# Output-projection operand split (high and low parts of M) moved into the sample SSM phase, with the SBUF layout rearranged for it

A Trainium2 kernel in raw Bass, reviewed for correctness before it was run.

## The reference

~~~python
import math
import jax, jax.numpy as jnp
from jax import lax
import numpy as np
D_MODEL = 1024
BATCH = 1
SEQ = 1024
DEPTH = 1
DEC_BATCH = 8
DEC_SEQ = 1
PAST_LEN = 1024
PAGE_SIZE = 128
HEAD_DIM = 64
N_HEADS = D_MODEL // HEAD_DIM
N_KV_HEADS = 4
ROT_DIM = HEAD_DIM // 4
ROPE_THETA = 500000.0
IDX_HEADS = 8
IDX_DIM = 64
TOPK_MAX = 256
Q_BLOCK = 128
SSM_HEAD_DIM = 64
SSM_HEADS = D_MODEL // SSM_HEAD_DIM
D_INNER = SSM_HEADS * SSM_HEAD_DIM
SSM_GROUPS = 4
D_STATE = 128
CONV_W = 4
CONV_DIM = D_INNER + 2 * SSM_GROUPS * D_STATE
SSD_CHUNK = 128
D_FF = 4 * D_MODEL
EPS = 1e-6
ATTN_W = N_HEADS * HEAD_DIM
KV_W = N_KV_HEADS * HEAD_DIM
IN_WIDTHS = (ATTN_W, KV_W, KV_W, IDX_HEADS * IDX_DIM, IDX_DIM, IDX_HEADS, D_INNER, CONV_DIM, SSM_HEADS, D_MODEL, D_MODEL)
D_IN_PROJ = ATTN_W + 2 * KV_W + IDX_HEADS * IDX_DIM + IDX_DIM + IDX_HEADS + D_INNER + CONV_DIM + SSM_HEADS + 2 * D_MODEL
kernel_name = "dsa_ssd_gated_hybrid_decode_step"
def _split(a, widths):
    idx = [int(i) for i in np.cumsum(np.array(widths))[:-1]]
    return jnp.split(a, idx, axis=-1)
def rmsnorm(x, w):
    xf = x.astype(jnp.float32)
    return xf * lax.rsqrt(jnp.mean(xf * xf, axis=-1, keepdims=True) + EPS) * w
def rope_partial(x, pos):
    half = ROT_DIM // 2
    inv = ROPE_THETA ** (-jnp.arange(half, dtype=jnp.float32) * 2.0 / ROT_DIM)
    ang = pos.astype(jnp.float32)[:, None] * inv[None, :]
    cos = jnp.cos(ang)[:, None, :]
    sin = jnp.sin(ang)[:, None, :]
    x1 = x[..., :half]
    x2 = x[..., half:ROT_DIM]
    return jnp.concatenate([x1 * cos - x2 * sin, x1 * sin + x2 * cos, x[..., ROT_DIM:]], axis=-1)
def sparse_attend(q, iq, iw, k, v, ik, q_pos, k_pos, topk):
    B, Tq = q.shape[0], q.shape[1]
    isc = jax.nn.relu(jnp.einsum('bthd,bsd->bths', iq, ik).astype(jnp.float32) * IDX_DIM ** -0.5)
    isc = jnp.einsum('bths,bth->bts', isc, iw.astype(jnp.float32))
    admissible = k_pos[None, :] <= q_pos[:, None]
    isc = jnp.where(admissible[None], isc, -jnp.inf)
    top_val, top_idx = lax.top_k(isc, topk)
    valid = jnp.isfinite(top_val)
    gather = jax.vmap(lambda a, i: a[i])
    kg = gather(k, top_idx)
    vg = gather(v, top_idx)
    qg = q.reshape(B, Tq, N_KV_HEADS, N_HEADS // N_KV_HEADS, HEAD_DIM)
    s = jnp.einsum('bthgd,btjhd->bthgj', qg, kg).astype(jnp.float32) * HEAD_DIM ** -0.5
    s = jnp.where(valid[:, :, None, None, :], s, -jnp.inf)
    p = jax.nn.softmax(s, axis=-1)
    o = jnp.einsum('bthgj,btjhd->bthgd', p.astype(vg.dtype), vg)
    return o.reshape(B, Tq, N_HEADS * HEAD_DIM)
def blocked_self_sparse_attention(q, iq, iw, k, v, ik, pos):
    B, T = q.shape[0], q.shape[1]
    nb = T // Q_BLOCK
    topk = min(TOPK_MAX, T // 4)
    def to_blocks(a):
        return jnp.swapaxes(a.reshape(B, nb, Q_BLOCK, *a.shape[2:]), 0, 1)
    def blk(args):
        qb, iqb, iwb, pb = args
        return sparse_attend(qb, iqb, iwb, k, v, ik, pb, pos, topk)
    out = lax.map(blk, (to_blocks(q), to_blocks(iq), to_blocks(iw), pos.reshape(nb, Q_BLOCK)))
    return jnp.swapaxes(out, 0, 1).reshape(B, T, N_HEADS * HEAD_DIM)
def causal_conv(u, prev, w, b):
    up = jnp.concatenate([prev.astype(u.dtype), u], axis=1)
    out = lax.conv_general_dilated(up, w[:, None, :].astype(u.dtype), (1,), 'VALID',
                                   dimension_numbers=('NWC', 'WIO', 'NWC'),
                                   feature_group_count=u.shape[-1])
    return jax.nn.silu(out + b), up[:, up.shape[1] - (CONV_W - 1):]
def ssd_scan(x, dt, a, bm, cm, s0, chunk):
    B, T, H, P = x.shape
    G, N = bm.shape[2], bm.shape[3]
    HG = H // G
    nc = T // chunk
    f32 = jnp.float32
    x = x.reshape(B, nc, chunk, G, HG, P).astype(f32)
    dt = dt.reshape(B, nc, chunk, G, HG).astype(f32)
    bm = bm.reshape(B, nc, chunk, G, N).astype(f32)
    cm = cm.reshape(B, nc, chunk, G, N).astype(f32)
    cs = jnp.cumsum(dt * a.reshape(G, HG).astype(f32), axis=2)
    seg = cs[:, :, :, None] - cs[:, :, None, :]
    mask = jnp.tril(jnp.ones((chunk, chunk), bool))[:, :, None, None]
    decay = jnp.exp(jnp.where(mask, seg, -jnp.inf))
    xdt = x * dt[..., None]
    cb = jnp.einsum('bcign,bcjgn->bcijg', cm, bm)
    y_diag = jnp.einsum('bcijg,bcijgh,bcjghp->bcighp', cb, decay, xdt)
    decay_end = jnp.exp(cs[:, :, -1:] - cs)
    st = jnp.einsum('bcjgn,bcjgh,bcjghp->bcghpn', bm, decay_end, xdt)
    chunk_decay = jnp.exp(cs[:, :, -1])
    def step(s, inp):
        dec, stc = inp
        return s * dec[..., None, None] + stc, s
    s_init = s0.astype(f32).reshape(B, G, HG, P, N)
    s_last, s_start = lax.scan(step, s_init, (jnp.moveaxis(chunk_decay, 1, 0), jnp.moveaxis(st, 1, 0)))
    s_start = jnp.moveaxis(s_start, 0, 1)
    y_off = jnp.einsum('bcign,bcghpn,bcigh->bcighp', cm, s_start, jnp.exp(cs))
    y = (y_diag + y_off).reshape(B, T, H, P)
    return y, s_last.reshape(B, H, P, N)
def gated_group_rmsnorm(y, z, w):
    g = (y * jax.nn.silu(z)).astype(jnp.float32)
    g = g.reshape(*y.shape[:-1], SSM_GROUPS, D_INNER // SSM_GROUPS)
    g = g * lax.rsqrt(jnp.mean(g * g, axis=-1, keepdims=True) + EPS)
    return g.reshape(y.shape) * w
def hybrid_layer(x, c, pos, past_kv, conv_prev, ssm_prev, w_ada, b_ada, norm1_w, w_in, conv_w, conv_b,
                 dt_bias, a_log, d_skip, ssm_norm_w, w_out, norm2_w, w_up, w_down):
    B, T, _ = x.shape
    mod = jax.nn.silu(c) @ w_ada + b_ada
    sh1, sc1, gt1, sh2, sc2, gt2 = [m[:, None, :] for m in jnp.split(mod, 6, axis=-1)]
    h = rmsnorm(x, norm1_w) * (1.0 + sc1) + sh1
    q, k, v, iq, ik, iw, z, xbc, dt, g_att, g_ssm = _split(h @ w_in, IN_WIDTHS)
    q = rope_partial(q.reshape(B, T, N_HEADS, HEAD_DIM), pos)
    k = rope_partial(k.reshape(B, T, N_KV_HEADS, HEAD_DIM), pos)
    v = v.reshape(B, T, N_KV_HEADS, HEAD_DIM)
    iq = rope_partial(iq.reshape(B, T, IDX_HEADS, IDX_DIM), pos)
    ik = rope_partial(ik[:, :, None, :], pos)[:, :, 0, :]
    iw = iw * IDX_HEADS ** -0.5
    if past_kv is None:
        att = blocked_self_sparse_attention(q, iq, iw, k, v, ik, pos)
    else:
        pk, pv, pik = past_kv
        kk = jnp.concatenate([pk.astype(k.dtype), k], axis=1)
        vv = jnp.concatenate([pv.astype(v.dtype), v], axis=1)
        ikk = jnp.concatenate([pik.astype(ik.dtype), ik], axis=1)
        L = kk.shape[1]
        att = sparse_attend(q, iq, iw, kk, vv, ikk, pos, jnp.arange(L), min(TOPK_MAX, L // 4))
    xbc, conv_new = causal_conv(xbc, conv_prev, conv_w, conv_b)
    xs, bm, cm = _split(xbc, (D_INNER, SSM_GROUPS * D_STATE, SSM_GROUPS * D_STATE))
    xs = xs.reshape(B, T, SSM_HEADS, SSM_HEAD_DIM)
    dt = jax.nn.softplus((dt + dt_bias).astype(jnp.float32))
    a = -jnp.exp(a_log.astype(jnp.float32))
    chunk = SSD_CHUNK if T % SSD_CHUNK == 0 else T
    y, ssm_new = ssd_scan(xs, dt, a, bm.reshape(B, T, SSM_GROUPS, D_STATE),
                          cm.reshape(B, T, SSM_GROUPS, D_STATE), ssm_prev, chunk)
    y = y + d_skip[:, None] * xs
    y = gated_group_rmsnorm(y.reshape(B, T, D_INNER), z, ssm_norm_w)
    merged = jax.nn.sigmoid(g_att) * att + jax.nn.sigmoid(g_ssm) * y
    x = x + gt1 * (merged @ w_out)
    h2 = rmsnorm(x, norm2_w) * (1.0 + sc2) + sh2
    x = x + gt2 * (jnp.square(jax.nn.relu(h2 @ w_up)) @ w_down)
    return x, (k, v, ik, conv_new, ssm_new)
def gather_pages(pool, page_table):
    g = pool[page_table]
    return g.reshape(g.shape[0], g.shape[1] * g.shape[2], *g.shape[3:])
def setup_inputs(seed: int = 0) -> dict:
    key = jax.random.key(seed)
    ks = jax.random.split(key, 32)
    n_pages = PAST_LEN // PAGE_SIZE
    n_phys = (5 * DEC_BATCH * n_pages) // 4
    def nrm(k, shape, s=1.0):
        return jax.random.normal(k, shape, jnp.float32) * s
    page_table = jax.random.permutation(ks[0], n_phys)[:DEC_BATCH * n_pages].reshape(DEC_BATCH, n_pages).astype(jnp.int32)
    dt0 = jnp.exp(jax.random.uniform(ks[1], (DEPTH, SSM_HEADS), jnp.float32, math.log(1e-3), math.log(1e-1)))
    return {
        "x_prompt": nrm(ks[2], (BATCH, SEQ, D_MODEL)),
        "x_sample": nrm(ks[3], (DEC_BATCH, DEC_SEQ, D_MODEL)),
        "cache_k": nrm(ks[4], (DEPTH, n_phys, PAGE_SIZE, N_KV_HEADS, HEAD_DIM)),
        "cache_v": nrm(ks[5], (DEPTH, n_phys, PAGE_SIZE, N_KV_HEADS, HEAD_DIM)),
        "cache_idx_k": nrm(ks[6], (DEPTH, n_phys, PAGE_SIZE, IDX_DIM)),
        "state_conv": nrm(ks[7], (DEPTH, DEC_BATCH, CONV_W - 1, CONV_DIM)),
        "state_ssm": nrm(ks[8], (DEPTH, DEC_BATCH, SSM_HEADS, SSM_HEAD_DIM, D_STATE), 0.5),
        "page_table": page_table,
        "c_prompt": nrm(ks[9], (BATCH, D_MODEL)),
        "c_sample": nrm(ks[10], (DEC_BATCH, D_MODEL)),
        "w_ada": nrm(ks[11], (DEPTH, D_MODEL, 6 * D_MODEL), D_MODEL ** -0.5),
        "b_ada": nrm(ks[12], (DEPTH, 6 * D_MODEL), 0.02),
        "norm1_w": 1.0 + nrm(ks[13], (DEPTH, D_MODEL), 0.02),
        "w_in": nrm(ks[14], (DEPTH, D_MODEL, D_IN_PROJ), D_MODEL ** -0.5),
        "conv_w": nrm(ks[15], (DEPTH, CONV_W, CONV_DIM), CONV_W ** -0.5),
        "conv_b": nrm(ks[16], (DEPTH, CONV_DIM), 0.02),
        "dt_bias": dt0 + jnp.log(-jnp.expm1(-dt0)),
        "a_log": jnp.log(jax.random.uniform(ks[17], (DEPTH, SSM_HEADS), jnp.float32, 1.0, 16.0)),
        "d_skip": 1.0 + nrm(ks[18], (DEPTH, SSM_HEADS), 0.02),
        "ssm_norm_w": 1.0 + nrm(ks[19], (DEPTH, D_INNER), 0.02),
        "w_out": nrm(ks[20], (DEPTH, D_MODEL, D_MODEL), D_MODEL ** -0.5),
        "norm2_w": 1.0 + nrm(ks[21], (DEPTH, D_MODEL), 0.02),
        "w_up": nrm(ks[22], (DEPTH, D_MODEL, D_FF), D_MODEL ** -0.5),
        "w_down": nrm(ks[23], (DEPTH, D_FF, D_MODEL), D_FF ** -0.5),
        "final_norm_w": 1.0 + nrm(ks[24], (D_MODEL,), 0.02),
    }
def reference(x_prompt, x_sample, cache_k, cache_v, cache_idx_k, state_conv, state_ssm, page_table,
              c_prompt, c_sample, w_ada, b_ada, norm1_w, w_in, conv_w, conv_b, dt_bias, a_log, d_skip,
              ssm_norm_w, w_out, norm2_w, w_up, w_down, final_norm_w):
    B, T = x_prompt.shape[0], x_prompt.shape[1]
    TS = x_sample.shape[1]
    past = page_table.shape[1] * cache_k.shape[2]
    pos_p = jnp.arange(T)
    pos_s = past + jnp.arange(TS)
    hp, hs = x_prompt, x_sample
    kp, vp, ikp, cvp, ssp = [], [], [], [], []
    ksm, vsm, iks, cvs, sss = [], [], [], [], []
    for l in range(DEPTH):
        lw = (w_ada[l], b_ada[l], norm1_w[l], w_in[l], conv_w[l], conv_b[l], dt_bias[l], a_log[l],
              d_skip[l], ssm_norm_w[l], w_out[l], norm2_w[l], w_up[l], w_down[l])
        conv0 = jnp.zeros((B, CONV_W - 1, CONV_DIM), x_prompt.dtype)
        ssm0 = jnp.zeros((B, SSM_HEADS, SSM_HEAD_DIM, D_STATE), jnp.float32)
        hp, (k1, v1, ik1, cv1, ss1) = hybrid_layer(hp, c_prompt, pos_p, None, conv0, ssm0, *lw)
        past_kv = (gather_pages(cache_k[l], page_table), gather_pages(cache_v[l], page_table),
                   gather_pages(cache_idx_k[l], page_table))
        hs, (k2, v2, ik2, cv2, ss2) = hybrid_layer(hs, c_sample, pos_s, past_kv, state_conv[l], state_ssm[l], *lw)
        kp.append(k1); vp.append(v1); ikp.append(ik1); cvp.append(cv1); ssp.append(ss1)
        ksm.append(k2); vsm.append(v2); iks.append(ik2); cvs.append(cv2); sss.append(ss2)
    y_prompt = rmsnorm(hp, final_norm_w)
    y_sample = rmsnorm(hs, final_norm_w)
    return (y_prompt, y_sample,
            jnp.stack(kp), jnp.stack(vp), jnp.stack(ikp), jnp.stack(cvp), jnp.stack(ssp),
            jnp.stack(ksm), jnp.stack(vsm), jnp.stack(iks), jnp.stack(cvs), jnp.stack(sss))
_drawn_inputs = setup_inputs
def setup_inputs(seed=0):
    import zlib
    import numpy as np
    out = dict(_drawn_inputs(seed))
    spreads = {}
    factors = {'d_skip': 36.677,
     'ssm_norm_w': 8.0,
     'norm2_w': 3.425,
     'final_norm_w': 2.745,
     'cache_k': 3.2,
     'cache_v': 3.204,
     'cache_idx_k': 3.546}
    for name, (base, spread) in spreads.items():
        noise = np.random.default_rng([zlib.crc32(name.encode()), seed]).standard_normal(out[name].shape)
        drawn = base * np.exp(spread * noise) if base else spread * noise
        out[name] = __import__('jax').numpy.asarray(drawn.astype(out[name].dtype))
    for name, factor in factors.items():
        out[name] = (out[name] * factor).astype(out[name].dtype)
    return out
~~~

## The kernel before

This version passed the check below.

Parts that the change does not touch are left out, as marked.

~~~python
from contextlib import ExitStack
import concourse.bass as bass
from concourse import mybir
from concourse.alu_op_type import AluOpType as ALU
F32 = mybir.dt.float32
F32R = mybir.dt.float32r
I32 = mybir.dt.int32
ACT = mybir.ActivationFunctionType
AX = mybir.AxisListType.X
P = 128
D = 1024
T = 1024
NB = 8
TT = T + NB
W3 = TT // 3
KT = D // P
NT = T // P
L = 1025
TOPK = 256
IDX_SCALE = 0.125
ATT_SCALE = 0.125
EPS = 1e-6
PICKED = -3.0e38
BARRED = -1.0e38
AWAY = -1.0e30
WIN = 7256
C_Q, C_K, C_IQ, C_IK, C_IW, C_Z, C_X, C_DT, C_G = 0, 1024, 1536, 2048, 2112, 2120, 3144, 5192, 5208
K_ID, K_ONE, K_HALF, K_LE, K_GT, K_DIAG, K_GE, K_COS, K_SIN = 0, 128, 256, 384, 512, 640, 768, 896, 896 + TT
K_SEL = K_SIN + TT
K_EXP = K_SEL + P
K_SH = K_EXP + 8 * P
K_BD = K_SH + 64
K_END = K_BD + 8
# ... lines 34 to 48 left out
def program(nc, x_prompt, x_sample, cache_k, cache_v, cache_idx_k, state_conv, state_ssm, page_table,
# ... lines 50 to 54 left out
    with ExitStack() as ctx:
        def sem(name):
            return ctx.enter_context(nc.semaphore(name))
        def sb(name, shape, dt=F32, where=ctx):
            return where.enter_context(nc.sbuf_tensor(name, shape, dt))
        d_x = nc.dram_tensor("scr_x", (KT, P, TT), F32).ap()
        d_q = nc.dram_tensor("scr_q", (KT, P, TT), F32).ap()
        d_z = nc.dram_tensor("scr_z", (KT, P, TT), F32).ap()
        d_g = nc.dram_tensor("scr_g", (2 * KT, P, TT), F32).ap()
        d_c = nc.dram_tensor("scr_c", (2 * KT, P, TT), F32).ap()
        pj = ctx.enter_context(nc.psum_tensor("pj", [P, 2, 3, 512], F32))
        px = ctx.enter_context(nc.psum_tensor("px", [P, 2, 512], F32))
# ... lines 67 to 121 left out
        PAIRS = ([("iq", n, False) for n in range(2)] + [("k", 0, False), ("v", 0, False), ("misc", 0, False)]
# ... lines 123 to 125 left out
        B_OUT = 2 * len(PAIRS)
        B_MLP = B_OUT + KT
        COL = {"iq": C_IQ, "k": C_K, "v": C_K + 256, "q": C_Q, "z": C_Z, "g": C_G, "x": C_X, "bc": C_X + D}
        N_ADA = 24
# ... lines 130 to 144 left out
        PAIR_AT = []
# ... lines 146 to 156 left out
        def split_block(pool, parts, kt, hs, link):
# ... lines 158 to 165 left out
            for n, (a, c0, c1) in enumerate(parts):
                ins = pool.tensor_tensor(wlo[:, hs, 0:kt, c0:c1], a, whi[:, hs, 0:kt, c0:c1].bitcast(F32), ALU.subtract)
                if n < len(parts) - 1:
                    ins.then_inc(s_part, 1)
# ... lines 170 to 174 left out
        parts_done = [0]
        def products(pe, hs, kt, ahi, alo):
            for n in range(3):
                c = slice(n * W3, n * W3 + W3)
                for k in range(kt):
                    for m, (w, a) in enumerate(((whi, ahi), (whi, alo), (wlo, ahi))):
                        ins = pe.matmul(pj[:, hs, n, 0:W3], w[:, hs, k], a[:, k, c],
                                        start=(k == 0 and m == 0), stop=(k == kt - 1 and m == 2))
            ins.then_inc(s_mm, 1)
        def first_products(pe, ahi, alo, ready):
            for k in range(KT):
                ready(k)
                for hs in range(2):
                    for n in range(3):
                        c = slice(n * W3, n * W3 + W3)
                        for m, (w, a) in enumerate(((whi, ahi), (whi, alo), (wlo, ahi))):
                            ins = pe.matmul(pj[:, hs, n, 0:W3], w[:, hs, k], a[:, k, c],
                                            start=(k == 0 and m == 0), stop=(k == KT - 1 and m == 2))
# ... lines 193 to 203 left out
        R = ExitStack()
        REGION = off(NT) + 2 * TT + 256 * (NT + 1)
        region = sb("region", [P, REGION], F32, R)
        xT = region[:, 0:KT * TT].rearrange("p (k t) -> p k t", k=KT)
        isc = region[:, 0:off(NT)]
# ... lines 209 to 215 left out
        with ExitStack() as A:
# ... lines 217 to 219 left out
            E = sb("E", [P, 2, TT], F32, A)
            ROT = sb("ROT", [P, TT], F32, A)
            O = sb("O", [P, 2, TT + 3], F32, A)
            cT = sb("cT", [P, KT, 9], F32, A)
            rows = sb("rows", [96, P], F32, A)
            rowb = sb("rowb", [64, P], F32, A)
            m8 = sb("m8", [P, 8], F32, A)
            dtx = sb("dtx", [P, 4, (NT + 1) * 16], F32, A)
            scn = E[0:24].rearrange("p a b -> p (a b)")[:, 0:2 * D]
            crow = ROT[0:9, 0:D]
            mod_rows = O[0:9, 0, 0:512]
            xin = O[:, :, 0:D]
            crst = E[0:11].rearrange("p a b -> p (a b)")[:, 0:2 * D]
        with ExitStack() as Bs:
            M = sb("M", [P, KT, TT], F32, Bs)
            gates = sb("gates", [P, 2, KT, NB], F32, Bs)
            k_hh = [w[:].rearrange("p u k n -> p u (k n)") for w in (whi, wlo)]
            k_lo = sb("k_lo", [P, 2, T], F32R, Bs)
            with ExitStack() as B1:
                xb = sb("xb", [P, 2, 16, P], F32, B1)
                zc, gc = (raw[:, s].rearrange("p (s k t) -> p s k t", s=2, k=KT) for s in range(2))
                dtc = sb("dtc", [P, 2, 16], F32, B1)
                dac = sb("dac", [P, 2, 16], F32, B1)
                ex = sb("ex", [P, 48], F32, B1)
                xdt = sb("xdt", [P, 16, 64], F32, B1)
                xw = sb("xw", [P, 16, 64], F32, B1)
                Bn = sb("Bn", [P, 4, P], F32, B1)
                cbm = sb("cbm", [P, 4, P], F32, B1)
                SM = sb("SM", [P, 2, 4, P], F32, B1)
                Lx = sb("Lx", [P, 2, 4, P], F32, B1)
                ML = sb("ML", [P, 2, 4, P], F32, B1)
                ST = sb("ST", [P, D], F32, B1)[:]
# ... lines 252 to 255 left out
            with ExitStack() as B2:
# ... lines 257 to 260 left out
                PT = sb("PT", [P, 2, D], F32, B2)
# ... lines 262 to 269 left out
                kTb = sb("kTb", [P, 2, 2, L], F32, B3)
                sg = sb("sg", [P, 4, KT, NB], F32, B3)
                scol = sb("scol", [P, 8], F32, B3)
                qz = sb("qz", [P, NB * 2 * P + 272], F32, B3)
                iqz = sb("iqz", [64, NB * 64 + 72], F32, B3)
                bwt = sb("bwt", [8, 64], F32, B3)[:]
                m8b = sb("m8b", [P, 8], F32, B3)
                bwz = sb("bwz", [64, 8], F32, B3)
                sS, sP = sb("sS", [P, L], F32, B3)[:], sb("sP", [P, L], F32, B3)[:]
                sT = sb("sT", [P, 9, P], F32, B3)
                vrow = sb("vrow", [1, NB, 256], F32, B3)[:]
            with ExitStack() as B4:
                S0 = sb("S0", [P, 2, KT, P], F32, B4)
                S1 = sb("S1", [P, 2, KT, P], F32, B4)
                S2 = sb("S2", [P, 2, KT, P], F32, B4)
                S3 = sb("S3", [P, KT, P], F32, B4)
                BX = sb("BX", [P, 8, 64], F32, B4)
                sq4 = sb("sq4", [P, 12, KT, NB], F32, B4)
                dT = sb("dT", [16, 2, NB], F32, B4)
        R.close()
        with ExitStack() as C:
            ahi = sb("ahi", [P, KT, TT], F32R, C)
            RC = sb("RC", [P, TT], F32, C)
            tmp8 = sb("tmp8", [P, 2, NB], F32, C)
            zero = sb("zero", [P, P], F32, C)[:]
            sb("room", [P, REGION + TT - (KT * TT + TT + 2 * NB + P)], F32, C)
            sb("keep_M", [P, KT, TT], F32, C)
            u_hi = sb("u_hi", [P, 2, 2, TT], F32R, C)
            alo = sb("alo", [P, KT, TT], F32R, C)
            u_lo = sb("u_lo", [P, 2, 2, TT], F32R, C)
            OC = sb("OC", [P, 2, TT], F32, C)
            wrow = sb("wrow", [P, D], F32, C)
            rt9 = sb("rt9", [P, 3, NT + 1], F32, C)
        x2T = M
        def norm_squares(act, src, sq, n):
            for k in range(KT):
                if 8 * n + k >= 2:
                    act.wait_ge(s_ss, 8 * n + k - 1)
                act.activation(sq[:, k % 2, 0:TT], src[:, k], ACT.Square).then_inc(s_sq, 1)
        def norm_sums(pe, sq, n):
            for k in range(KT):
# ... lines 311 to 330 left out
        def norm_hi(act, dst, hi, n):
            for k in range(KT):
                act.wait_ge(s_h, 2 * (8 * n + k) + 2)
                act.activation(hi[:, k], dst[:, k % 2, 0:TT], ACT.Copy).then_inc(s_hh, 1)
        def norm_lo(pool, dst, hi, lo, n):
            for k in range(KT):
                pool.wait_ge(s_hh, 8 * n + k + 1)
                pool.tensor_tensor(lo[:, k], dst[:, k % 2, 0:TT], hi[:, k].bitcast(F32), ALU.subtract).then_inc(s_hl, 1)
        ROPE = [0, 1, 2, 3, 4, 5, 8] + list(range(10, 18))
        IDX = [(t, h) for t in range(2, NT) for h in range(8)]
# ... lines 341 to 407 left out
        def pe_phase_a(pe):
# ... lines 409 to 443 left out
            pe.wait_ge(s_split, 2)
            first_products(pe, act_hi, act_lo, lambda k: pe.wait_ge(s_hl, k + 1))
            pe_blocks(pe, 2, 8)
            pe.wait_ge(s_ev, 10)
# ... lines 448 to 479 left out
        def act_phase_a(act, link):
            act.wait_ge(s_crow, 32)
            act.activation(crow, crow, ACT.Silu).then_inc(s_csil, 1)
            for t in range(NT + 1):
                w = P if t < NT else NB
                act.wait_ge(s_xt, t + 1)
                act.activation(xT[:, :, t * P:t * P + w], pjf[t % 2][:, 0:D].rearrange("p (k t) -> p k t", k=KT)[:, :, 0:w],
                               ACT.Copy).then_inc(s_xe, 1)
            act.wait_ge(s_xe, NT + 1)
            act.dma_start(d_x.rearrange("k p t -> p k t"), xT).then_inc(s_xs, 16)
# ... lines 490 to 493 left out
            with act.Fori(0, N_ADA // 2) as i:
                for s in range(2):
                    act.wait_ge(s_ada, i * 2 + (s + 1))
                    act.activation(mod_rows[:, s * 256:s * 256 + 256], pj[0:9, 0, s, 0:256], ACT.Copy).then_inc(s_arow, 1)
            norm_hi(act, O, act_hi, 0)
            pending = []
# ... lines 500 to 505 left out
            def rope_in(b, r):
                s = b % 2
                act.wait_ge(s_mm, b + 1)
                if r >= 2:
                    act.wait_ge(s_rope, r - 1)
                act.activation(three(E[:, s]), prod[s], ACT.Copy).then_inc(s_ev, 1)
            r = 0
            act.wait_ge(s_ss, 8)
            for b in range(10):
# ... lines 515 to 517 left out
                else:
                    act.wait_ge(s_mm, b + 1)
                    if b < 8:
                        act.wait_ge(s_xs, 16)
                        act.activation(three(vT[:, b - 6]), prod[b % 2], ACT.Copy).then_inc(s_ev, 1)
                    else:
                        act.activation(three(mT[:]), prod[b % 2], ACT.Copy).then_inc(s_ev, 1)
            for t in range(NT + 1):
                w, s = (P if t < NT else NB), t % 2
                act.wait_ge(s_tr, t + 1)
                if t >= 2:
                    act.wait_ge(s_natd[s], 48 * (t // 2))
                    act.wait_ge(s_nat, 2 * t - 2)
                act.activation(nst[0:w, s, 0:512], pjf[s][0:w, 0:512], ACT.Copy).then_inc(s_te, 1)
                act.activation(nst[0:w, s, 512:624], pjf[s][0:w, 512:624], ACT.Copy).then_inc(s_te, 1)
                act.wait_ge(s_te, 2 * t + 2)
                if t < NT:
# ... lines 535 to 576 left out
            def conv_out(m):
                s = m % 2
                act.wait_ge(s_conv, m + 1)
                link(act.activation(E[:, s], E[:, s], ACT.Silu))
                link(act.activation(convS[:, m], E[:, s, T:TT], ACT.Copy))
                put(s, d_c[m], E[:, s])
            for m in range(16):
# ... lines 584 to 586 left out
                if m >= 2:
                    act.wait_ge(s_conv, m - 1)
                link(act.activation(three(O[:, s, 3:3 + TT]), prod[s], ACT.Copy))
                act.activation(three(E[:, s]), prod[s], ACT.Identity, bias=par[:, 80 + m:81 + m],
                               scale=taps[:, 48 + m:49 + m]).then_inc(s_ev, 1)
# ... lines 592 to 597 left out
            for j in range(2):
                link(act.activation(crst[:, j * 512:j * 512 + 512].rearrange("r (u a d) -> r a u d", u=2, a=4),
                                    pjf[0][0:11, j * 512:j * 512 + 512].rearrange("r (a u d) -> r a u d", u=2, a=4), ACT.Copy))
            link(act.activation(crst[:, D:2 * D], pjf[1][0:11, 0:D], ACT.Copy))
            store(act, conv_prompt[0, 0], crst[0:3])
            store(act, conv_sample[0, :, 2], crst[3:11])
# ... lines 604 to 711 left out
        ROUNDS = TOPK // 8
# ... lines 713 to 721 left out
        N_PAR = 9 + 12 + 5
        TURN = [p + 8 if p < 8 else p - 8 if p < 16 else p for p in range(32)]
        NC = NT // 2
        SD = {n: sem("ssd_" + n) for n in (
# ... lines 726 to 836 left out
        def act_ssd(act, link):
# ... lines 838 to 844 left out
            def chunk(at, s, i, later):
                act.wait_ge(SD["xt"], at(1, 1))
                act.activation(Bn[:], pj[:, 0, 2].rearrange("p (g n) -> p g n", g=4), ACT.Copy).then_inc(SD["bn"], 1)
                act.wait_ge(SD["cum"], at(1, 1))
                act.activation(ex[:], px[:, 1, 0:48], ACT.Exp).then_inc(SD["ex"], 1)
# ... lines 850 to 862 left out
            act.wait_ge(SD["stt"], 1)
            act.activation(yn[:], pjf[0][:, 0:D], ACT.Copy).then_inc(SD["ste"], 1)
            act.wait_ge(SD["ste"], 1)
            store(act, ssm_prompt[0, 0].rearrange("(m h) p n -> (h p) m n", m=KT), yn[:].rearrange("p (m n) -> p m n", m=KT))
# ... lines 867 to 965 left out
        ST_ALL = 4 + 12 + 8
        HEADS = [(t, 4 * j + a, j, u, 8 * j + 4 * u + a) for t in range(NT) for j in range(2) for a in range(4) for u in range(2)]
        s_q = [sem("s_q0"), sem("s_q1")]
        s_ga = s_natd
        AT = {n: sem("att_" + n) for n in ("kh", "kl", "q", "s", "m", "nm", "p", "t", "c0", "c1", "o", "n", "nt", "nr", "mul")}
        N_HEADS = len(HEADS)
        GA_BASE = (48 * 5, 48 * 4)
# ... lines 973 to 989 left out
        def pool_att(pool, link):
# ... lines 991 to 993 left out
            for t in range(1, NT):
# ... lines 995 to 999 left out
                for u in range(2):
                    low = slice(64 - 64 * u, P - 64 * u)
                    link(pool.tensor_tensor(q_hl[low, s, u], qt[s][low, u], q_hl[low, s, u].bitcast(F32), ALU.subtract))
                pool.sem_inc(AT["q"], 1)
        def act_keys(act):
            act.wait_ge(s_mm, B_OUT)
            for j in range(2):
                for u in range(2):
                    for half in range(2):
                        act.activation(k_hh[j][64 * half:64 * half + 64, u], kT[64 * u:64 * u + 64, j, 0:T], ACT.Copy
                                       ).then_inc(AT["kh"], 1)
        def pool_keys(pool, link):
            for j in range(2):
                pool.wait_ge(AT["kh"], 4 * j + 4)
                for u in range(2):
                    p = slice(64 * u, 64 * u + 64)
                    pool.tensor_tensor(k_lo[p, j], kT[p, j, 0:T], k_hh[j][p, u].bitcast(F32), ALU.subtract).then_inc(AT["kl"], 1)
                    pool.wait_ge(AT["kl"], 2 * j + u + 1)
        def groups(t):
# ... lines 1019 to 1079 left out
        def act_att(act, link):
            act.wait_ge(SD["ste"], 1)
            act.wait_ge(SD["done"], NT)
            act.wait_ge(s_q[0], 64)
            act.activation(q_hl[:, 0], qt[0][:], ACT.Copy).then_inc(AT["kh"], 1)
            for n in range(N_HEADS + 2):
                if n < N_HEADS:
# ... lines 1087 to 1094 left out
        def second(act, n):
            t = HEADS[n][0]
            if groups(t) == 2:
                act.wait_ge(AT["t"], count(n + 1, 0) + count(n + 1, 1))
                if n >= 2:
                    act.wait_ge(AT["o"], n - 1)
                act.activation(PT[:, n % 2, 512:P * (t + 1)], pj[:, 1, 2, 0:P * (t + 1) - 512], ACT.Copy).then_inc(AT["c1"], 1)
        def dve_att(dve, link):
            dve.wait_ge(SD["done"], NT)
            dve.wait_ge(AT["kh"], 9)
            for u in range(2):
                low = slice(64 - 64 * u, P - 64 * u)
                link(dve.tensor_tensor(q_hl[low, 0, u], qt[0][low, u], q_hl[low, 0, u].bitcast(F32), ALU.subtract))
            dve.sem_inc(AT["q"], 1)
            def first(n):
# ... lines 1110 to 1153 left out
        PG_BASE = (512, 512, 16 * 5, 16 * 4)
# ... lines 1155 to 1160 left out
        SA = {n: sem("smp_" + n) for n in ("iqz", "it", "ik", "is", "relu", "w", "wc", "sc", "scc", "pick",
# ... lines 1162 to 1268 left out
        def act_smp(act, link):
# ... lines 1270 to 1272 left out
            for b in range(NB):
# ... lines 1274 to 1277 left out
                if b >= 2:
                    act.wait_ge(SA["is"], b - 1)
                act.activation(kTb[0:64, s, 0, 0:T], (pxf, pjf[1])[s][0:64, 0:T], ACT.Copy).then_inc(SA["ik"], 1)
                act.activation(kTb[0:64, s, 0, T:L], ikT[0:64, T + b:T + b + 1], ACT.Copy).then_inc(SA["ik"], 1)
            act.wait_ge(SA["is"], NB)
            act.activation(sS[0:64], pjf[0][0:64, 0:L], ACT.Relu, scale=IDX_SCALE).then_inc(SA["relu"], 1)
            act.wait_ge(SA["sc"], 1)
            act.activation(sP[0:8], pjf[1][0:8, 0:L], ACT.Copy).then_inc(SA["scc"], 1)
            for b in range(NB):
                act.wait_ge(SA["kt"], b + 1)
                page_loads(act, ks, (b + 4,))
                act.wait_ge(SA["is"], NB + max(b - 1, 0))
                act.activation(kTb[:, b % 2, 0, 0:T], pxf, ACT.Copy).then_inc(SA["k0"], 1)
                act.activation(kTb[:, b % 2, 1, 0:T], pjf[1][:, 0:T], ACT.Copy).then_inc(SA["k1"], 1)
                act.activation(kTb[:, b % 2, :, T:L], kT[:, :, T + b:T + b + 1], ACT.Copy).then_inc(SA["k1"], 1)
            act.wait_ge(SA["nm"], 1)
            act.activation(sS, pjf[0][:, 0:L], ACT.Exp, bias=scol[:, 1:2], scale=ATT_SCALE, accum_out=scol[:, 2:3]
                           ).then_inc(SA["p"], 1)
            act.wait_ge(SA["pt"], 1)
            act.activation(sT[:, 0:8], pxf.rearrange("p (k c) -> p k c", k=8), ACT.Copy).then_inc(SA["ptc"], 1)
            act.activation(sT[0:1, 8], pj[0:1, 1, 0, 0:P], ACT.Copy).then_inc(SA["ptc"], 1)
            page_loads(act, ks, range(12, 16))
            for g in range(NB // 2):
                act.wait_ge(SA["o"], 2 * g + 2)
                act.activation(heads_out[:, 2 * g:2 * g + 2], pj[0:16, g // 3, g % 3].rearrange("p (b n) -> p b n", b=2), ACT.Copy
                               ).then_inc(SA["ptc"], 1)
        def dve_smp(dve, link):
# ... lines 1305 to 1326 left out
            link(dve.reciprocal(scol[:, 3:4], scol[:, 2:3]))
            dve.tensor_scalar(sS, sS, scol[:, 3:4], None, ALU.mult).then_inc(SA["pn"], 1)
            dve.wait_ge(SA["pt"], 2)
            for j in range(2):
                for u in range(2):
                    p = slice(64 * u, 64 * u + 64)
                    h = 8 * j + 4 * u
                    link(dve.tensor_copy(sg[p, 3, 4 * j:4 * j + 4], px[p, 0, j * P:j * P + P].rearrange("p (b h) -> p h b", h=16)[:, h:h + 4]))
            dve.wait_ge(s_vec, 96 + 48)
            link(dve.tensor_tensor(M[:, :, T:TT], sg[:, 3], sg[:, 1], ALU.mult))
            dve.tensor_copy(gates[:, 0:2], sg[:, 0:4:2]).then_inc(SA["att"], 1)
            dve.wait_ge(SA["att"], 1)
        s_s0 = [sem("s_s00"), sem("s_s01")]
        s_s1 = [sem("s_s10"), sem("s_s11")]
        SS = {n: sem("sss_" + n) for n in ("dt", "dtc", "e", "ec", "dec", "bx", "bc", "s1", "new", "y", "g", "sq", "ss", "rt", "m")}
        y8, dt8, dc8, xd8, g8, w8 = (sq4[:, n] for n in range(6))
        sq8, rt8 = sq4[:, 6], sq4[:, 7, 0:2]
        def sp_sss(sp):
            sp.wait_ge(SA["att"], 1)
            for b in range(NB):
                s = b % 2
                if b >= 2:
                    sp.wait_ge(SS["s1"], b - 1)
                for j in range(2):
                    for u in range(2):
# ... lines 1352 to 1366 left out
                for w in range(4):
                    ins = pe.matmul(pj[:, b % 2, 0, w * P:w * P + P], BX[:, 2 * w:2 * w + 2].rearrange("p u d -> p (u d)"), ident,
                                    start=True, stop=True)
                ins.then_inc(SS["bc"], 1)
            pe.wait_ge(SS["sq"], 1)
            for j in range(2):
                for a in range(4):
                    ins = pe.matmul(px[:, 1, j * 8:j * 8 + 8], halves, sq8[:, 4 * j + a], start=(a == 0), stop=(a == 3))
            ins.then_inc(SS["ss"], 1)
        def act_sss(act, link):
            act.wait_ge(SS["ec"], 1)
            act.activation(dc8, dc8, ACT.Exp).then_inc(SS["dec"], 1)
            for b in range(NB):
                act.wait_ge(SS["new"], b + 1)
                for j in range(2):
                    for u in range(2):
                        h = 8 * j + 4 * u
                        act.dma_start(ssm_sample[0, b, h:h + 4].rearrange("a d n -> d a n"),
                                      S1[64 * u:64 * u + 64, b % 2, 4 * j:4 * j + 4]).then_inc(s_s1[b % 2], 16)
            act.wait_ge(SS["g"], 1)
            act.activation(sq8, g8, ACT.Square).then_inc(SS["sq"], 1)
            act.wait_ge(SS["ss"], 1)
            act.activation(rt8, px[:, 1, 0:16].rearrange("p (j b) -> p j b", j=2), ACT.Sqrt, bias=eps[:], scale=1.0 / 256
                           ).then_inc(SS["rt"], 1)
            for s in range(2):
                act.wait_ge(s_s1[s], 64 * 4)
        def pool_sss(pool, link):
            pool.wait_ge(SS["dec"], 1)
            for b in range(NB):
                s = b % 2
                pool.wait_ge(s_s0[s], 64 * (b // 2 + 1))
                if b >= 2:
                    pool.wait_ge(s_s1[s], 64 * (b // 2))
                    pool.wait_ge(SS["y"], b - 1)
                pool.tensor_tensor(S1[:, s], S0[:, s], dc8[:, :, b:b + 1].broadcast_to([P, KT, P]), ALU.mult).then_inc(SS["s1"], 1)
        def dve_sss(dve, link):
            dve.wait_ge(SS["dt"], 1)
            dve.tensor_copy(dT[:], px[0:16, 1, 0:16].rearrange("p (w b) -> p w b", w=2)).then_inc(SS["dtc"], 1)
            dve.wait_ge(SS["e"], 1)
            e = px[:, 0, 0:P].rearrange("p (m w b) -> p m w b", m=KT, w=2)
            link(dve.tensor_copy(dt8, e[:, :, 0]))
            dve.tensor_copy(dc8, e[:, :, 1]).then_inc(SS["ec"], 1)
            link(dve.tensor_tensor(xd8, dt8, convS[:, 0:KT], ALU.mult))
            def spread(b):
                if b:
                    dve.wait_ge(SS["bc"], b)
                dve.tensor_copy(BX[:], convS[:, KT:16, b:b + 1].broadcast_to([P, 8, 64])).then_inc(SS["bx"], 1)
            spread(0)
# ... lines 1415 to 1431 left out
            link(dve.tensor_tensor(w8, convS[:, 0:KT], dskip[:].unsqueeze(2).broadcast_to([P, KT, NB]), ALU.mult))
            link(dve.tensor_tensor(g8, y8, w8, ALU.add))
            dve.tensor_tensor(g8, g8, gates[:, 0], ALU.mult).then_inc(SS["g"], 1)
            dve.wait_ge(SS["g"], 1)
            dve.wait_ge(SS["rt"], 1)
            link(dve.reciprocal(rt8, rt8))
            for j in range(2):
                link(dve.tensor_tensor(g8[:, 4 * j:4 * j + 4], g8[:, 4 * j:4 * j + 4], rt8[:, j:j + 1].broadcast_to([P, 4, NB]), ALU.mult))
            link(dve.tensor_tensor(g8, g8, par[:, 72:80].unsqueeze(2).broadcast_to([P, KT, NB]), ALU.mult))
            link(dve.tensor_tensor(g8, g8, gates[:, 1], ALU.mult))
            dve.tensor_tensor(M[:, :, T:TT], M[:, :, T:TT], g8, ALU.add).then_inc(SS["m"], 1)
        FS = 16
        s_mh, s_ml, s_uh, s_ul = (sem(n) for n in ("s_mh", "s_ml", "s_uh", "s_ul"))
        s_yt, s_ye = sem("s_yt"), sem("s_ye")
        s_yo = [sem("s_yo0"), sem("s_yo1")]
        wo_view = [raw[:, s].rearrange("p (k n) -> p k n", k=KT) for s in range(2)]
        N0 = len(PAIRS)
        def out_at(n):
            return raw_at[(N0 + n) % 2] + 64 * (n // 2 + 1)
        SU, SV = (N0 + 4) % 2, (N0 + 5) % 2
        MLP_AT = [raw_at[s] + 128 for s in range(2)]
        def sp_out(sp, out_pairs):
            sp.wait_ge(SA["o"], NB)
            for n in out_pairs:
                s = (N0 + n) % 2
                sp.wait_ge(s_split, 2 * (N0 + n) - 2)
                for j in range(2):
                    for u in range(2):
                        sp.dma_start(wo_view[s][64 * u:64 * u + 64, 4 * j:4 * j + 4], w_out2[j, u][:, :, n * 256:n * 256 + 256]
                                     ).then_inc(s_raw[s], 16)
        def sp_mlp(sp):
            sp.wait_ge(SS["m"], 1)
            sp.dma_start(wrow[:], final_norm_w.unsqueeze(0).broadcast_to([P, D])).then_inc(s_par, 16)
            x3 = d_x.rearrange("k p t -> p k t")
            sp.wait_ge(s_ml, 2)
            sp.dma_start(x2T[:, 0:2], x3[:, 0:2]).then_inc(s_crow, 16)
            sp.wait_ge(s_ml, KT)
            sp.dma_start(x2T[:, 2:KT], x3[:, 2:KT]).then_inc(s_cst, 16)
            def up(e):
                sp.dma_start(wo_view[SU], w_up2[:, :, bass.ds(e * 256, 256)]).then_inc(s_raw[SU], 16)
            def down(e):
                sp.dma_start(raw[:, SV].rearrange("p (k n) -> p k n", k=2), w_dn3[bass.ds(e, 1)].rearrange("e p k n -> p (e k) n")
                             ).then_inc(s_raw[SV], 16)
            sp.wait_ge(s_split, B_MLP - 2)
            up(0)
            sp.wait_ge(s_split, B_MLP)
            down(0)
            sp.wait_ge(s_split, B_MLP + 2)
            up(1)
# ... lines 1481 to 1494 left out
        def pool_mlp(pool, link):
# ... lines 1496 to 1509 left out
            def down(at, block):
                pool.wait_ge(s_raw[SV], at(16, MLP_AT[SV] + 16))
                for b in range(8):
                    pool.wait_ge(s_mm, at(10, block + b - 1))
                    half_split(pool, dn[:, :, b * P:b * P + P], 2, b % 2, link)
            up(lambda per, c: c, B_MLP, 1)
            norm_lo(pool, OC, ahi, alo, 1)
            with pool.Fori(0, FS - 1) as e:
                link.enter(e, 10)
                up(lambda per, c: e * per + c, B_MLP + 2, 2)
                down(lambda per, c: e * per + c, B_MLP + 4)
            link.leave(FS - 1)
            down(lambda per, c: (FS - 1) * per + c, B_MLP + 2)
        def half_split(pool, src, kt, hs, link):
            link(pool.tensor_tensor(whi[:, hs, 0:kt], src, zero.unsqueeze(1).broadcast_to([P, kt, P]), ALU.add))
            pool.tensor_tensor(wlo[:, hs, 0:kt], src, whi[:, hs, 0:kt].bitcast(F32), ALU.subtract).then_inc(s_split, 1)
        def slices(eng, step, link, per=0):
            with eng.Fori(0, FS // 2 - 1) as i:
                if link:
                    link.enter(i, 2 * per)
                for s in range(2):
                    step(lambda n, c: i * (2 * n) + (s * n + c), s)
            if link:
                link.leave(FS // 2 - 1)
            step(lambda n, c: (FS - 2) * n + c, 0)
        def pe_mlp(pe):
            pe.wait_ge(SS["m"], 1)
            pe.wait_ge(s_split, B_OUT + 2)
            first_products(pe, ahi, alo, lambda k: pe.wait_ge(s_ml, k + 1))
            with pe.Fori(1, KT // 2) as i:
                for s in range(2):
                    pe.wait_ge(s_split, i * 2 + (B_OUT + s + 1))
                    pe.wait_ge(s_evd, i * 2 + (s - 1))
                    products(pe, s, KT, ahi, alo)
            pe.wait_ge(s_evd, KT)
            norm_sums(pe, OC, 1)
            def down(at, s, block, last=False):
                pe.wait_ge(s_ul, at(2, 2))
                for m in range(KT):
                    pe.wait_ge(s_split, at(10, block + m + 1))
                    if m < 2 and not last:
# ... lines 1551 to 1556 left out
            def step(at, s):
                for b in range(2):
                    pe.wait_ge(s_split, at(10, B_MLP + 2 + b + 1))
                    pe.wait_ge(s_evd, at(KT, KT + b - 1))
                    products(pe, b, KT, ahi, alo)
                down(at, s, B_MLP + 4)
            pe.wait_ge(s_split, B_MLP + 2)
            pe.wait_ge(s_rt, 2)
            first_products(pe, ahi, alo, lambda k: pe.wait_ge(s_hl, 8 + k + 1))
            pe.wait_ge(s_ev, B_OUT + 2)
            slices(pe, step, None)
            down(lambda per, c: (FS - 1) * per + c, 1, B_MLP + 2, last=True)
            pe.wait_ge(s_evd, KT + KT * FS)
            for t in range(NT + 1):
                w = P if t < NT else NB
                if t >= 2:
                    pe.wait_ge(s_ye, t - 1)
                for k in range(KT):
                    ins = pe.transpose(pjf[t % 2][0:w, k * P:k * P + P], x2T[:, k, t * P:t * P + w], ident)
                ins.then_inc(s_yt, 1)
        def act_mlp(act, link):
            act.wait_ge(SS["m"], 1)
            for k in range(KT):
                act.activation(ahi[:, k], M[:, k], ACT.Copy).then_inc(s_mh, 1)
            act.wait_ge(s_x2, KT)
            norm_squares(act, x2T, OC, 1)
            norm_root(act, RC[:], 1)
            norm_hi(act, OC, ahi, 1)
            def up(at, s, e):
                for b in range(2):
                    act.wait_ge(s_mm, at(10, B_MLP + 2 * e + b + 1))
                    if e:
                        act.wait_ge(s_ul, at(2, b + 1))
                    act.activation(three(OC[:, b]), prod[b], ACT.Relu).then_inc(s_ev, 1)
                for b in range(2):
                    act.wait_ge(s_sq2, at(2, 2 * e + b + 1))
                    act.activation(u_hi[:, s, b], OC[:, b], ACT.Copy).then_inc(s_uh, 1)
            up(lambda per, c: c, 0, 0)
            slices(act, lambda at, s: up(at, 1 - s, 1), None)
            for t in range(NT + 1):
                w = P if t < NT else NB
                act.wait_ge(s_yt, t + 1)
                act.activation(RC[0:w, 0:D], pjf[t % 2][0:w, 0:D], ACT.Square, accum_out=rt9[0:w, 0, t:t + 1]).then_inc(s_fn, 1)
                act.wait_ge(s_fn, t + 1)
                act.activation(rt9[0:w, 1, t:t + 1], rt9[0:w, 0, t:t + 1], ACT.Sqrt, bias=eps[0:w], scale=1.0 / D).then_inc(s_rt, 1)
        def add_gated(dve, slot, m, gate, signal):
            x, g = x2T[:, m], modT[:, gate + m, 8:9]
            a = x[:, 0:2 * W3].rearrange("p (a b) -> p a b", a=2)
            end = W3 - NB
            dve.scalar_tensor_tensor(a, prod[slot][:, 0:2], g, a, ALU.mult, ALU.add).then_inc(s_add, 1)
            dve.scalar_tensor_tensor(x[:, 2 * W3:T], prod[slot][:, 2, 0:end], g, x[:, 2 * W3:T], ALU.mult, ALU.add).then_inc(s_add, 1)
            dve.tensor_tensor(tmp8[:, slot], prod[slot][:, 2, end:W3], modT[:, gate + m, 0:8], ALU.mult).then_inc(s_add, 1)
        def dve_mlp(dve, link):
            dve.wait_ge(SS["m"], 1)
            for k in range(KT):
                dve.wait_ge(s_mh, k + 1)
                dve.tensor_tensor(alo[:, k], M[:, k], ahi[:, k].bitcast(F32), ALU.subtract).then_inc(s_ml, 1)
            dve.wait_ge(s_crow, 48)
            for m in range(KT):
                if m == 2:
                    dve.wait_ge(s_cst, 32)
                dve.wait_ge(s_mm, B_OUT + m + 1)
                add_gated(dve, m % 2, m, 16, None)
                dve.wait_ge(s_add, 3 * m + 3)
                dve.tensor_tensor(x2T[:, m, T:TT], x2T[:, m, T:TT], tmp8[:, m % 2], ALU.add).then_inc(s_x2, 1)
                dve.sem_inc(s_evd, 1)
            dve.wait_ge(s_x2, KT)
            dve.wait_ge(s_rt, 2)
            link(dve.reciprocal(RC[:], RC[:]))
            norm_apply(dve, link, x2T, RC[:], OC, par[:, 56:64], 24 // 8, 32 // 8, 1)
            def up(at, s, e):
# ... lines 1628 to 1630 left out
                for b in range(2):
                    dve.wait_ge(s_uh, at(2, 2 * e + b + 1))
                    dve.tensor_tensor(u_lo[:, s, b], OC[:, b], u_hi[:, s, b].bitcast(F32), ALU.subtract).then_inc(s_ul, 1)
            def down(at, block):
                for m in range(KT):
# ... lines 1636 to 1640 left out
                    dve.sem_inc(s_evd, 1)
            up(lambda per, c: c, 0, 0)
            slices(dve, lambda at, s: (up(at, 1 - s, 1), down(at, B_MLP + 4)), None)
            down(lambda per, c: (FS - 1) * per + c, B_MLP + 2)
            dve.wait_ge(s_par, 16 * N_PAR + 16)
            for t in range(NT + 1):
# ... lines 1647 to 1724 left out
_INS = ["x_prompt", "x_sample", "cache_k", "cache_v", "cache_idx_k", "state_conv", "state_ssm", "page_table",
        "c_prompt", "c_sample", "w_ada", "b_ada", "norm1_w", "w_in", "conv_w", "conv_b", "dt_bias", "a_log", "d_skip",
        "ssm_norm_w", "w_out", "norm2_w", "w_up", "w_down", "final_norm_w"]
_OUTS = [(1, T, D), (NB, 1, D), (1, 1, T, 4, 64), (1, 1, T, 4, 64), (1, 1, T, 64), (1, 1, 3, 2 * D),
         (1, 1, 16, 64, P), (1, NB, 1, 4, 64), (1, NB, 1, 4, 64), (1, NB, 1, 64), (1, NB, 3, 2 * D), (1, NB, 16, 64, P)]
def kernel(**inputs):
# ... lines 1731 to 1735 left out
    for name in _INS:
        a = np.ascontiguousarray(inputs[name])
        arrays["in_" + name] = a
        args.append(nc.dram_tensor("in_" + name, a.shape, mybir.dt.from_np(a.dtype), kind="ExternalInput").ap())
    arrays["in_consts"] = constants()
    args.append(nc.dram_tensor("in_consts", (P, K_END), F32, kind="ExternalInput").ap())
    for i, shape in enumerate(_OUTS):
        args.append(nc.dram_tensor(f"out_{i}", shape, F32, kind="ExternalOutput").ap())
# ... lines 1744 to 1747 left out
~~~

## The change

The prompt columns of `M` are final before the sample state update begins, so their fp32r high and low parts can be made while that phase runs. ScalarE writes `ahi[:, k, 0:T]` and GpSimd writes `alo[:, b, 0:T]` during the sample SSM steps, which leaves only the eight sample columns to split after `SS["m"]`. To let `alo` coexist with the state buffers, `gates` moves below `M`, `alo` moves directly above `M`, and `keep_low` pushes `S0` and the rest past the end of `alo`.

~~~diff
--- before.py
+++ after.py
@@ -230,10 +230,10 @@
             mod_rows = O[0:9, 0, 0:512]
             xin = O[:, :, 0:D]
             crst = E[0:11].rearrange("p a b -> p (a b)")[:, 0:2 * D]
         with ExitStack() as Bs:
+            gates = sb("gates", [P, 2, KT, NB], F32, Bs)
             M = sb("M", [P, KT, TT], F32, Bs)
-            gates = sb("gates", [P, 2, KT, NB], F32, Bs)
             k_hh = [w[:].rearrange("p u k n -> p u (k n)") for w in (whi, wlo)]
             k_lo = sb("k_lo", [P, 2, T], F32R, Bs)
             with ExitStack() as B1:
                 xb = sb("xb", [P, 2, 16, P], F32, B1)
@@ -278,8 +278,9 @@
                 sS, sP = sb("sS", [P, L], F32, B3)[:], sb("sP", [P, L], F32, B3)[:]
                 sT = sb("sT", [P, 9, P], F32, B3)
                 vrow = sb("vrow", [1, NB, 256], F32, B3)[:]
             with ExitStack() as B4:
+                sb("keep_low", [P, KT * TT - 2 * T], F32, B4)
                 S0 = sb("S0", [P, 2, KT, P], F32, B4)
                 S1 = sb("S1", [P, 2, KT, P], F32, B4)
                 S2 = sb("S2", [P, 2, KT, P], F32, B4)
                 S3 = sb("S3", [P, KT, P], F32, B4)
@@ -291,12 +292,12 @@
             ahi = sb("ahi", [P, KT, TT], F32R, C)
             RC = sb("RC", [P, TT], F32, C)
             tmp8 = sb("tmp8", [P, 2, NB], F32, C)
             zero = sb("zero", [P, P], F32, C)[:]
-            sb("room", [P, REGION + TT - (KT * TT + TT + 2 * NB + P)], F32, C)
+            sb("room", [P, REGION + TT + 2 * KT * NB - (KT * TT + TT + 2 * NB + P)], F32, C)
             sb("keep_M", [P, KT, TT], F32, C)
+            alo = sb("alo", [P, KT, TT], F32R, C)
             u_hi = sb("u_hi", [P, 2, 2, TT], F32R, C)
-            alo = sb("alo", [P, KT, TT], F32R, C)
             u_lo = sb("u_lo", [P, 2, 2, TT], F32R, C)
             OC = sb("OC", [P, 2, TT], F32, C)
             wrow = sb("wrow", [P, D], F32, C)
             rt9 = sb("rt9", [P, 3, NT + 1], F32, C)
@@ -1335,8 +1336,10 @@
             dve.wait_ge(s_vec, 96 + 48)
             link(dve.tensor_tensor(M[:, :, T:TT], sg[:, 3], sg[:, 1], ALU.mult))
             dve.tensor_copy(gates[:, 0:2], sg[:, 0:4:2]).then_inc(SA["att"], 1)
             dve.wait_ge(SA["att"], 1)
+        assert NB == KT
+        s_mh, s_ml = sem("s_mh"), sem("s_ml")
         s_s0 = [sem("s_s00"), sem("s_s01")]
         s_s1 = [sem("s_s10"), sem("s_s11")]
         SS = {n: sem("sss_" + n) for n in ("dt", "dtc", "e", "ec", "dec", "bx", "bc", "s1", "new", "y", "g", "sq", "ss", "rt", "m")}
         y8, dt8, dc8, xd8, g8, w8 = (sq4[:, n] for n in range(6))
@@ -1375,8 +1378,10 @@
             ins.then_inc(SS["ss"], 1)
         def act_sss(act, link):
             act.wait_ge(SS["ec"], 1)
             act.activation(dc8, dc8, ACT.Exp).then_inc(SS["dec"], 1)
+            for k in range(KT):
+                act.activation(ahi[:, k, 0:T], M[:, k, 0:T], ACT.Copy).then_inc(s_mh, 1)
             for b in range(NB):
                 act.wait_ge(SS["new"], b + 1)
                 for j in range(2):
                     for u in range(2):
@@ -1398,8 +1403,10 @@
                 if b >= 2:
                     pool.wait_ge(s_s1[s], 64 * (b // 2))
                     pool.wait_ge(SS["y"], b - 1)
                 pool.tensor_tensor(S1[:, s], S0[:, s], dc8[:, :, b:b + 1].broadcast_to([P, KT, P]), ALU.mult).then_inc(SS["s1"], 1)
+                pool.wait_ge(s_mh, b + 1)
+                pool.tensor_tensor(alo[:, b, 0:T], M[:, b, 0:T], ahi[:, b, 0:T].bitcast(F32), ALU.subtract).then_inc(s_ml, 1)
         def dve_sss(dve, link):
             dve.wait_ge(SS["dt"], 1)
             dve.tensor_copy(dT[:], px[0:16, 1, 0:16].rearrange("p (w b) -> p w b", w=2)).then_inc(SS["dtc"], 1)
             dve.wait_ge(SS["e"], 1)
@@ -1440,9 +1447,9 @@
             link(dve.tensor_tensor(g8, g8, par[:, 72:80].unsqueeze(2).broadcast_to([P, KT, NB]), ALU.mult))
             link(dve.tensor_tensor(g8, g8, gates[:, 1], ALU.mult))
             dve.tensor_tensor(M[:, :, T:TT], M[:, :, T:TT], g8, ALU.add).then_inc(SS["m"], 1)
         FS = 16
-        s_mh, s_ml, s_uh, s_ul = (sem(n) for n in ("s_mh", "s_ml", "s_uh", "s_ul"))
+        s_uh, s_ul = sem("s_uh"), sem("s_ul")
         s_yt, s_ye = sem("s_yt"), sem("s_ye")
         s_yo = [sem("s_yo0"), sem("s_yo1")]
         wo_view = [raw[:, s].rearrange("p (k n) -> p k n", k=KT) for s in range(2)]
         N0 = len(PAIRS)
@@ -1462,11 +1469,10 @@
         def sp_mlp(sp):
             sp.wait_ge(SS["m"], 1)
             sp.dma_start(wrow[:], final_norm_w.unsqueeze(0).broadcast_to([P, D])).then_inc(s_par, 16)
             x3 = d_x.rearrange("k p t -> p k t")
-            sp.wait_ge(s_ml, 2)
+            sp.wait_ge(s_ml, KT + 1)
             sp.dma_start(x2T[:, 0:2], x3[:, 0:2]).then_inc(s_crow, 16)
-            sp.wait_ge(s_ml, KT)
             sp.dma_start(x2T[:, 2:KT], x3[:, 2:KT]).then_inc(s_cst, 16)
             def up(e):
                 sp.dma_start(wo_view[SU], w_up2[:, :, bass.ds(e * 256, 256)]).then_inc(s_raw[SU], 16)
             def down(e):
@@ -1534,9 +1540,10 @@
             step(lambda n, c: (FS - 2) * n + c, 0)
         def pe_mlp(pe):
             pe.wait_ge(SS["m"], 1)
             pe.wait_ge(s_split, B_OUT + 2)
-            first_products(pe, ahi, alo, lambda k: pe.wait_ge(s_ml, k + 1))
+            pe.wait_ge(s_ml, KT + 1)
+            first_products(pe, ahi, alo, lambda k: None)
             with pe.Fori(1, KT // 2) as i:
                 for s in range(2):
                     pe.wait_ge(s_split, i * 2 + (B_OUT + s + 1))
                     pe.wait_ge(s_evd, i * 2 + (s - 1))
@@ -1575,10 +1582,9 @@
                     ins = pe.transpose(pjf[t % 2][0:w, k * P:k * P + P], x2T[:, k, t * P:t * P + w], ident)
                 ins.then_inc(s_yt, 1)
         def act_mlp(act, link):
             act.wait_ge(SS["m"], 1)
-            for k in range(KT):
-                act.activation(ahi[:, k], M[:, k], ACT.Copy).then_inc(s_mh, 1)
+            act.activation(ahi[:, :, T:TT], M[:, :, T:TT], ACT.Copy).then_inc(s_mh, 1)
             act.wait_ge(s_x2, KT)
             norm_squares(act, x2T, OC, 1)
             norm_root(act, RC[:], 1)
             norm_hi(act, OC, ahi, 1)
@@ -1607,11 +1613,10 @@
             dve.scalar_tensor_tensor(x[:, 2 * W3:T], prod[slot][:, 2, 0:end], g, x[:, 2 * W3:T], ALU.mult, ALU.add).then_inc(s_add, 1)
             dve.tensor_tensor(tmp8[:, slot], prod[slot][:, 2, end:W3], modT[:, gate + m, 0:8], ALU.mult).then_inc(s_add, 1)
         def dve_mlp(dve, link):
             dve.wait_ge(SS["m"], 1)
-            for k in range(KT):
-                dve.wait_ge(s_mh, k + 1)
-                dve.tensor_tensor(alo[:, k], M[:, k], ahi[:, k].bitcast(F32), ALU.subtract).then_inc(s_ml, 1)
+            dve.wait_ge(s_mh, KT + 1)
+            dve.tensor_tensor(alo[:, :, T:TT], M[:, :, T:TT], ahi[:, :, T:TT].bitcast(F32), ALU.subtract).then_inc(s_ml, 1)
             dve.wait_ge(s_crow, 48)
             for m in range(KT):
                 if m == 2:
                     dve.wait_ge(s_cst, 32)
~~~

## The check

The check is the build for the chip, then a run in the instruction-level simulator with its race detector on. The run must end, and the outputs must be finite and agree with the reference within bounds. The ways it can end:

A. it passes
B. a data race: two accesses to the same memory (SBUF, PSUM or DRAM) that nothing orders, a PSUM bank conflict among them
C. a semaphore race: a wait that different increments can meet, or an increment or clear that is not ordered with a wait and can change what the wait sees
D. deadlock or hang: instructions wait on each other for ever, whether the build finds the cycle, the simulator stops, or the run times out
E. NaN or inf turns up in an output or on the way
F. wrong values: finite, but they differ from the reference by more than the check allows
G. a read of memory that was never written or still holds another tile's data, or an access out of bounds
H. the build refuses the kernel: no space, an operand or instruction that the hardware rules do not allow, or a check of the builder such as low-precision accumulation
I. the chip stops the program with an error

## The review, before the run

**Addresses, in floats per partition.** `M` used to start at REGION+TT. It now starts 128 later, because `gates` (2·8·8 = 128) precedes it. `room` grows by `2 * KT * NB` = 128, so `keep_M` still covers `M`, and `gates` lies inside `room`, which nothing in C touches. `k_lo` and every B1–B3 tile keep their addresses.

From the end of `M`, `alo` takes 0..8256. `k_lo` takes 0..2048 and `keep_low` 2048..8256 (8·1032 − 2048 = 6208), so `S0` starts exactly where `alo` ends. S0, S1, S2, S3, BX, sq4 and dT end at 16720. They overlap only `u_hi`, `u_lo` and the start of `OC`, all first written after `SS["m"]`.

**`ahi` over the old region (least trusted).** ScalarE now writes it after `SS["ec"]`, not `SS["m"]`.
- VectorE raises "ec" only after `dve.wait_ge(SA["att"], 1)`. That follows `SA["pt"]` ≥ 2, hence PE's last sample product and the `heads_out` copies.
- ScalarE's own reads of `kT` and `ikT` fed PE earlier through "k1" and "ik".
- Beside the split's own reads, the state phase reads `convS`, `dskip`, `par`, `gates`, `eps`, `dtn`, `dta`, constants in `cst`, the sample columns of `M` and B4 tiles. `convS` is declared in the omitted part. The `room` formula gives R as exactly region plus one TT-wide piece, and the region holds live scores, keys and values while `convS` is filled, so `convS` must lie elsewhere.

**`alo` over `k_lo` and B3.** GpSimd waits for `SS["dec"]`, which follows "ec", so every B3 reader is finished. The moved S tiles cover B3 bytes they did not cover before. Their loads wait for `SA["att"]` and VectorE's writes follow its own wait on it.

**`M`.** Columns 0:T get no write in the shown state phase; VectorE writes only `M[:, :, T:TT]`. GpSimd's last read of `M[:, 7, 0:T]` is unordered with that write, but the elements are disjoint. The same holds for `ahi` and `alo`: sample columns and prompt columns never share a byte. This is a false alarm only if the detector compares bounding ranges.

**Counts.** `s_mh` gets 8 from `act_sss` and 1 from `act_mlp`. GpSimd waits for b+1 (1..8) and VectorE for 9. `s_ml` gets 8 from GpSimd and 1 from VectorE, and PE and SP wait only for 9. Two engines raise it unordered, but 9 is the total, so no subset meets the wait.

**Reload of `M`.** SP overwrites `M` with `x2T` after `s_ml` ≥ 9. That covers GpSimd's reads, ScalarE's prompt reads through `s_mh` ≥ 8, ScalarE's sample read through `s_mh` ≥ 9 and VectorE's sample read through its own increment. PE's reads of both operands are covered the same way.

**Deadlock.** ScalarE's eight copies wait for nothing beyond "ec", so GpSimd's `s_mh` waits are always met. "new", "y" and `s_s1` keep their earlier chain. ScalarE still drains `s_s1` to 256 before it reaches `u_hi`, which now covers `S1`.

**Operands.** GpSimd already writes F32R low parts in `norm_lo`, and the sliced `.bitcast(F32)` form exists elsewhere. GpSimd touches no PSUM here. The arithmetic is unchanged. `ahi` and `alo` are fully written: 0:T for eight k, then T:TT. `NB == KT` is asserted and both are 8.

**Space.** C grows by 512 bytes per partition; B4 (25104 above R) stays below C (28011). The Trainium skill's SBUF page gives about 208 KiB usable. The omitted allocations prevent an exact total, so a small refusal risk remains.

Chances: A 81%, B 8%, C 2%, D 2%, E 1%, F 1%, G 1%, H 4%, I 0%.

Forecast: A.

## The result

The version passed the check.

## Which parts matter

Each of these was run through the same check:

- the change without its part at lines 1402 to 1444 (from `def dve_sss(dve, link):`) of the kernel before: was refused by the build ("AssertionError: semaphore name "s_mh" already allocated /   line 1747, in kernel: program(nc, *args) /   line 1449, in program: s_mh, s_ml, s_uh, s_ul = (sem(n) for n in ("s_mh", "s_ml", "s_uh", "s_ul"))")
- the change without its part at lines 1466 to 1538 (from `sp.wait_ge(s_ml, 2)`) of the kernel before: failed with a data race ("RaceCondition: Single-core race (core 0) / READ(ahi) without proper synchronization with prior op WRITE(ahi) which is Activation instruction #731, but this READ is only synchronized with Activation instructions through #730. / Prior Instruction I-11097 : ACT Activation wait:S[sss_m]>=1 out=[dt.float32r@ahi_set+1024:[[8256, 128], [1032, 8], [1, 8]]] in=[dt.float32@M_set+1024:[[8256, 128], [1032, 8], [1, 8]], 0, 1, 0] func=ActivationFunctionType.Copy  update:S[s_mh]++1")
- the change without its part at lines 1579 to 1613 (from `for k in range(KT):`) of the kernel before: failed with a data race ("RaceCondition: Single-core race (core 0) / WRITE(ahi) without proper synchronization with prior op READ(ahi) which is Pool instruction #313, but this WRITE is only synchronized with Pool instructions through #312. / Prior Instruction I-2449 :  PL TensorTensor wait:S[s_mh]>=8 out=[dt.float32r@alo_set+7224:[[8256, 128], [1, 1024]]] in=[dt.float32@M_set+7224:[[8256, 128], [1, 1024]], dt.float32@ahi_set+7224:[[8256, 128], [1, 1024]]] op=AluOpType.subtract  update:S[s_ml]++1")

## Why

**Sample columns against prompt columns.** `act_sss` writes `ahi[:, k, 0:T]` and GpSimd writes `alo[:, b, 0:T]`. Columns `T:TT` are split only after `SS["m"]`, by `act.activation(ahi[:, :, T:TT], M[:, :, T:TT], ACT.Copy)` and one VectorE subtract.

The late copy may overlap GpSimd's last subtract. The run without the part at lines 1579 to 1613 shows that order is missing. There ScalarE still rewrote whole rows of `ahi` after `SS["m"]`, and the tool found its write "only synchronized with Pool instructions through #312", not with #313. The quoted instruction waits for `S[s_mh]>=8` and starts at 7224 = 7·1032, so it is trip b = 7.

Nothing after that subtract leads to `SS["m"]`; its own increment goes to `s_ml`. In the passing version the late copy waits on the same `SS["m"]`. For row 7 it writes 8248 to 8255, while the subtract reads 7224 to 8247. The exact elements are disjoint although the outer ranges overlap. VectorE's late writes to `M` and `alo` rest on the same split of columns.

**The counts.** In the lines shown, `s_mh` is raised only by ScalarE, eight times and then once. GpSimd waits for 1 to 8 and VectorE for 9. `s_ml` is raised eight times by GpSimd and once by VectorE, with no order between GpSimd's eighth raise and VectorE's. The waits on it in the lines shown are all `KT + 1` = 9, the total, so no subset can meet them.

The run without the part at lines 1466 to 1538 kept the old `k + 1` waits on PE. GpSimd alone can bring `s_ml` to 8, so PE could pass all of them before the sample columns of `ahi` and `alo` were written. The tool's message fits this, though it does not name the reading engine: a READ of `ahi` unsynchronized with the Copy at `ahi_set+1024`, which is column T = 1024.

**Reuse of `M`.** SP now reloads all of `x2T`, which is `M`, after `sp.wait_ge(s_ml, KT + 1)`. GpSimd's reads end before its eighth increment. VectorE's increment follows `s_mh` ≥ 9, which follows ScalarE's reads.

**Placement.** From the end of `M`, `alo` covers 0 to 8256. `k_lo` takes 2048 and `keep_low` 6208, so `S0` starts at 8256. Without `keep_low`, GpSimd would write low parts over state tiles still in use (not run). Without the extra 128 in `room`, `alo` would start inside the last 128 columns of `M[:, 7]` (not run).

**`ahi` over the old region.** The early copies follow `act.wait_ge(SS["ec"], 1)`. VectorE raises "ec" after `dve.wait_ge(SA["att"], 1)`, which closes the sample attention. A copy placed before the attentions' last reads of the region could overwrite keys or scores still being read (not run).

**What is not settled.** The run without the part at lines 1402 to 1444 stopped on the doubled name `s_mh`. It shows that the old declaration cannot stay beside the new one, and nothing about the GpSimd lines in that part. The layout parts and the early ScalarE copies were not run alone. No run shown measures time.

## On a chip

The pass does not show that the moved work saves time. The Trainium skill's SBUF page says that a VectorE instruction with two SBUF inputs and a GpSimd instruction that reads SBUF exclude each other on a shared port, so GpSimd's subtracts may wait for VectorE during the state phase, or hold it up. No chip run is shown.

## The review in hindsight

The review was right, and two steps decided it. The first was "9 is the total, so no subset meets the wait". The run with the old waits shows the race that a smaller count on PE lets in.

The second was that GpSimd's last read is unordered with the late writes, "but the elements are disjoint". The run that rewrote whole rows confirmed the missing order, and the pass confirms that disjoint columns were enough for this check.

The review left open whether the detector compares bounding ranges, and put 8% on B. For this pair the runs answer it: the late copy's range, 1024 to 8255, spans the read at 7224 to 8247, and the version passed.

Some links were inferred rather than read, the place of `convS` among them. "hence PE's last sample product" rests on sample-attention lines of PE that are not printed. The inference fits the pass.

## What to carry to other kernels

When work on part of a buffer moves earlier, each later wait that guards both parts must cover the early and late pieces together. If two engines raise one semaphore in no fixed order, check which sets of raises can meet each wait; here the later waits are for the total.

A signal that closes a phase does not cover a compute instruction added at that phase's end unless its own increment, or that of a later compute instruction or drain on its engine, leads to the signal. Either order the later access behind that instruction, for example by a wait on its own semaphore, or, as here in SBUF, keep the later access to elements it never touches, and compute those elements. In PSUM disjoint elements are not enough: the Trainium skill's PSUM page says that two engines in the same bank and quadrant collide even at disjoint columns.
